# A change to a kernel

A Trainium2 kernel in raw Bass. Each change is traced through the code before it is run; then its result is given, and at the end why.

## The inputs

From the reference program:

~~~python
D_MODEL = 2048
BATCH = 1
SEQ = 256
DEPTH = 2
HEAD_DIM = 128
A_HEADS = 6
A_HALF = HEAD_DIM // 2
A_WIDTH = A_HEADS * HEAD_DIM
B_HEADS = 6
B_WIDTH = B_HEADS * HEAD_DIM
B_Q_RANK = 512
B_KV_RANK = 256
IDX_HEADS = 16
IDX_DIM = 64
TOPK_MAX = 256
C_GROUPS = 4
C_GROUP_DIM = 128
C_WIDTH = C_GROUPS * C_GROUP_DIM
CHUNK = 128
MIX_WIDTH = A_WIDTH + B_WIDTH + C_WIDTH
IN_SIZES = (A_WIDTH, A_WIDTH, A_WIDTH, B_Q_RANK, B_KV_RANK, IDX_DIM, IDX_HEADS, C_WIDTH, C_WIDTH)
IN_COLS = sum(IN_SIZES)
MEM_LEN = 256
X_HEADS = 4
X_DIM = 128
FFN_HIDDEN = ((-(-8 * D_MODEL // 3) + 255) // 256) * 256
REL_BUCKETS = 32
REL_MAX_DIST = 128
REL_HEADS = A_HEADS + B_HEADS
Q_BLOCK = 128
EPS = 1e-6
DEPTH_2 = 1
HEAD_DIM_2 = 64
N_Q_HEADS = D_MODEL // 128
N_KV_HEADS = 4
Q_PER_KV = N_Q_HEADS // N_KV_HEADS
ATTN_W = N_Q_HEADS * HEAD_DIM_2
KV_W = N_KV_HEADS * HEAD_DIM_2
WINDOW = 128
BLOCK = 128
SSM_W = D_MODEL // 2
GROUP = 16
N_GROUPS = SSM_W // GROUP
STATE = 64
NORM_EPS = 1e-6
def setup_inputs(seed=0):
    out = dict(first_inputs(seed))
    for name, value in second_inputs(seed + 1).items():
        if name != "x":
            out[name + "_2"] = value
    return out
def setup_inputs(seed=0):
    import zlib
    import numpy as np
    out = dict(_drawn_inputs(seed))
    spreads = {}
    factors = {'c_ln_g': 2.932,
     'c_ln_b': 6.368,
     'norm_w_2': 8.0,
     'q_norm_w_2': 8.0,
     'k_norm_w_2': 8.0,
     'sinks_2': 8.0,
     'A_re_2': 64.0,
     'A_im_2': 64.0,
     'log_dt_2': 64.0,
     'B_re_2': 64.0,
     'B_im_2': 64.0,
     'C_re_2': 64.0,
     'C_im_2': 64.0,
     'b_glu_2': 53.093}
    for name, (base, spread) in spreads.items():
        noise = np.random.default_rng([zlib.crc32(name.encode()), seed]).standard_normal(out[name].shape)
        drawn = base * np.exp(spread * noise) if base else spread * noise
        out[name] = __import__('jax').numpy.asarray(drawn.astype(out[name].dtype))
    for name, factor in factors.items():
        out[name] = (out[name] * factor).astype(out[name].dtype)
    return out
~~~

## The kernel

This version passes the check below. Parts that the changes do not touch are left out, as marked.

~~~python
import math
from contextlib import ExitStack
import concourse.bass as bass
import numpy as np
from concourse import mybir
F32 = mybir.dt.float32
F32R = mybir.dt.float32r
ALU = mybir.AluOpType
ACT = mybir.ActivationFunctionType
AX = mybir.AxisListType
P = 128
D = 2048
KD = D // P
T = 256
NT = T // P
L = 2
# ... lines 17 to 19 left out
FF = 5632
# ... lines 21 to 23 left out
KU = 2
W = 512
SLOTS = 4
# ... lines 27 to 30 left out
        self.name, self.kchunks, self.width, self.form = name, kchunks, width, form
        self.unit, self.index = unit, index
        self.ku = KU * W // width if name in PACKED else KU
        self.units = kchunks // self.ku
        self.parity, self.turn = index % 2, index // 2
        self.end = unit + self.units
        self.blocks = width // P
def plan(specs):
    groups, unit = {}, 0
    for n, (name, kchunks, width, form) in enumerate(specs):
        groups[name] = Group(name, kchunks, width, form, unit, n)
# ... lines 42 to 44 left out
NJ = FF // W
START = [(f"mem_{a}{l}", KD, W, form) for l in range(L) for a, form in (("k", "C"), ("v", "T"))]
MG, MU = plan(START)
LAYER = [("cq", KD, W, "T"), ("ckv", KD, 336, "T"), ("qk0", KD, W, "C"), ("qi0", 4, W, "C"), ("uv1", 2, 256, "T"),
# ... lines 49 to 59 left out
LG, LU = plan(LAYER)
LN = len(LAYER)
NARROW = {g.unit + n: g.width for g in LG.values() if g.name not in PACKED and g.width < W for n in range(g.units)}
SECOND = [("q0", KD, W, "T"), ("q1", KD, W, "T"), ("kv", KD, W, "T"), ("u0", KD, W, "C"), ("u1", KD, W, "C")]
# ... lines 64 to 73 left out
SG, SU = plan(SECOND)
# ... lines 75 to 79 left out
    units = [("unit", g, n) for g in groups for n in range(g.units)]
# ... lines 81 to 87 left out
MIX_ORDER = (2, 0, 1, 3)
# ... lines 89 to 100 left out
    for tag, at, pitch, late in (("b", ends["uk1"] + 2, 2.7, (1, 2, 3, 4)),
                                 ("a", ends["va1"] - 2.4, 2, (1, 1.35, 2.35, 3.35))):
# ... lines 103 to 135 left out
LTP = numbered(LTURNS)
NTP = len(LTP)
NCT = 8
# ... lines 139 to 176 left out
STP = numbered(STURNS + ([] if len(STURNS) % 2 == 0 else ["end"]))
# ... lines 178 to 185 left out
class Pos:
    def __init__(self, layer, turn=None):
        self.layer, self.turn = layer, turn
    def n(self, kind, count):
        per, step, before = COUNTS[kind] if isinstance(kind, str) else (kind, 0, 0)
        if self.layer is None:
            return count
        value = self.layer * per + (before + count)
        return value if self.turn is None or not step else self.turn * step + value
# ... lines 195 to 205 left out
SC, _at = {}, 0
for _name, _n in [("norm_w", KD), ("mem_g", L * KD), ("q_w", 1), ("k_w", 1), ("b_glu", KD), ("skip", NCT),
                  ("A_re", 32), ("A_im", 32), ("log_dt", 32), ("halves", 2)]:
    SC[_name] = slice(_at, _at + _n)
    _at += _n
NSC = _at
TOEP = 384
NQ = 16
def build(nc, stream, x, mem, params, rows, post_g, sparams, sinks, onehot, rel, b_rows, c_pack, out,
          toep_scratch, mem_scratch, turn_scratch, map_scratch, b_scratch, u_scratch):
    ctx = ExitStack()
    with ctx:
        place = [nc.sbuf_base + (-nc.sbuf_base) % 512]
        base = place[0]
        ctx.enter_context(nc.sbuf_tensor("arena", [P, (nc.sbuf_usable_end - base) // 4 - 16], F32))
# ... lines 221 to 228 left out
        hi = [sb(f"hi{s}", [P, KU, W], F32R) for s in range(SLOTS)]
        lo = [sb(f"lo{s}", [P, KU, W], F32R) for s in range(SLOTS)]
        h = sb("h", [P, NT, D])
        x_at = place[0]
        xh = sb("xh", [P, KD, T], F32R)
        xl = sb("xl", [P, KD, T], F32R)
# ... lines 235 to 248 left out
        spar = sb("spar", [P, NSC])
# ... lines 250 to 266 left out
        cq = sb("cq", [P, NT, W])
# ... lines 268 to 347 left out
        acc = [ctx.enter_context(nc.psum_tensor(f"acc{n}", [P, NT, W], F32)) for n in range(2)]
        tp = [ctx.enter_context(nc.psum_tensor(f"tp{n}", [P, 4, T], F32)) for n in range(2)]
        accC = [a[:, :, :].rearrange("p a (b t) -> p (a b) t", t=T) for a in acc]
        def sem(name):
            return ctx.enter_context(nc.semaphore(name))
        raw_loaded = [sem(f"raw_loaded{s}") for s in range(SLOTS)]
        hi_done = sem("hi_done")
        split_done = sem("split_done")
        unit_used = sem("unit_used")
        acc_read = [sem(f"acc_read{n}") for n in range(2)]
        tp_full = sem("tp_full")
        tp_read = [sem(f"tp_read{n}") for n in range(2)]
# ... lines 360 to 376 left out
        par_loaded = sem("par_loaded")
# ... lines 378 to 381 left out
        h_quads = sem("h_quads")
# ... lines 383 to 385 left out
        out_squares = sem("out_squares")
        first_tile = sem("first_tile")
        out_sums = sem("out_sums")
# ... lines 389 to 394 stand in the diff
        y_taken = sem("y_taken")
        first_squares = sem("first_squares")
        rs_spread = sem("rs_spread")
# ... lines 398 to 427 left out
        par2_loaded = sem("par2_loaded")
# ... lines 429 to 495 left out
        def part_of(slot, g, k):
            if g.name in PACKED:
                return flat(slot)[:, k * g.width:(k + 1) * g.width]
            return slot[:, k, 0:g.width]
        def width_of(pos, u):
            return NARROW.get(u, W) if pos.layer in range(L) else W
        def pcol(name, n=0):
            return par[:, PC[name].start + n:PC[name].start + n + 1]
# ... lines 504 to 506 left out
        def see_turn(eng, pos, turn):
            eng.wait_ge(tp_full, pos.n("turn", turn + 1))
            return tp[turn % 2]
# ... lines 510 to 545 left out
        def _(sp):
# ... lines 547 to 561 left out
        def _(pe):
            def product(pos, g, a_h, a_l, only=None, quad_ready=None, unit_ready=None, also_read=None):
                a = (accC if g.form == "C" else acc)[g.parity]
                for n in range(g.units) if only is None else (only,):
                    if n == 0:
                        pe.wait_ge(acc_read[g.parity], pos.n("acc", g.turn + 1))
                        if also_read is not None:
                            also_read()
                    if unit_ready is not None:
                        unit_ready(n)
                    if quad_ready is not None and n % 2 == 0:
                        quad_ready(n // 2)
                    s = (g.unit + n) % SLOTS
                    pe.wait_ge(split_done, pos.n("unit", g.unit + n + 1 + SLOTS))
                    for k in range(g.ku):
                        c = n * g.ku + k
                        first, final = c == 0, c == g.kchunks - 1
                        high, low = part_of(hi[s], g, k), part_of(lo[s], g, k)
                        if g.form == "T":
                            for t in range(NT):
                                o = a[:, t, 0:g.width]
                                ah, al = a_h[:, c, t * P:(t + 1) * P], a_l[:, c, t * P:(t + 1) * P]
                                nc.tensor.matmul(o, ah, high, start=first, stop=False)
                                nc.tensor.matmul(o, ah, low, start=False, stop=False)
                                last = nc.tensor.matmul(o, al, high, start=False, stop=final)
                        else:
                            for b in range(g.blocks):
                                o = a[:, b, :]
                                wh, wl = hi[s][:, k, b * P:(b + 1) * P], lo[s][:, k, b * P:(b + 1) * P]
                                nc.tensor.matmul(o, wh, a_h[:, c, :], start=first and b % 2 == 0, stop=False,
                                                 skip_group_check=True)
                                nc.tensor.matmul(o, wh, a_l[:, c, :], start=False, stop=False, skip_group_check=True)
                                last = nc.tensor.matmul(o, wl, a_h[:, c, :], start=False, stop=final,
                                                        skip_group_check=True)
                    last.then_inc(unit_used, 1)
            def last_product(pos, g, a_h, a_l, also_read=None):
                early = g.units - 2
# ... lines 599 to 601 left out
                for t in range(NT):
                    for n in range(early, g.units):
                        if n == 0 and t == 0:
                            pe.wait_ge(acc_read[g.parity], pos.n("acc", g.turn + 1))
# ... lines 606 to 608 left out
                        if t == 0:
                            pe.wait_ge(split_done, pos.n("unit", g.unit + n + 1 + SLOTS))
                        for k in range(KU):
                            c = n * KU + k
                            ah, al = a_h[:, c, t * P:(t + 1) * P], a_l[:, c, t * P:(t + 1) * P]
# ... lines 614 to 617 left out
                        if t == NT - 1:
                            last.then_inc(unit_used, 1)
                    if t == 0:
                        last.then_inc(first_tile, 1)
            def transposes(pos, turn, blocks, begins=True, ends=True):
# ... lines 623 to 625 left out
                if ends:
                    last.then_inc(tp_full, 1)
            def norm(pos, k, tag, turns):
# ... lines 629 to 641 left out
            def raw_norm(pos, k, tag, turns):
                def tile(o, q, t):
                    for c in range(4):
                        last = nc.tensor.transpose(o[:, c, t * P:(t + 1) * P],
                                                   h[:, t, (4 * q + c) * P:(4 * q + c + 1) * P], ident[:, :])
                    return last
                def quad(q):
                    o = take_turn(pe, pos, turns[f"{tag}{q}"])
                    for t in range(NT):
                        pe.wait_ge(h_quads, pos.n(24, 8 * k + 2 * q + t + 1))
# ... lines 652 to 672 stand in the diff
                    if n == 3:
                        last_product(pos, LG[f"{tag}{n}"], a_h, a_l, also_read=squared)
                    else:
                        product(pos, LG[f"{tag}{n}"], a_h, a_l, quad_ready=None if n else quad_ready,
                                also_read=squared)
            pe.sem_inc(unit_used, SLOTS)
            pe.wait_ge(const_ready, 1)
            pos = Pos(None)
            def mem_quad(q):
# ... lines 682 to 687 left out
                last.then_inc(tp_full, 1)
            def mem_ready(n):
# ... lines 690 to 692 left out
                if n == 2:
                    pe.wait_ge(start_loaded, 32)
                    pe.wait_ge(acc_read[1], 1)
# ... lines 696 to 703 left out
            for n in range(MG["mem_v0"].units):
                product(pos, MG["mem_v0"], xh, xl, only=n)
                if n == 4:
                    pe.wait_ge(mem_spread, 1)
                    for t in range(NT):
                        transposes(pos, MTP[f"rsb{t}"], [(0, 0, rs_wide[:, t, :])])
            for n in range(MG["mem_k1"].units):
                product(pos, MG["mem_k1"], xh, xl, only=n, quad_ready=lambda q: pe.wait_ge(mem_split, q + 1))
# ... lines 712 to 724 stand in the diff
                            product(pos, g, cqh, cql, only=n)
                        else:
                            product(pos, g, ckh, ckl, only=n)
# ... lines 728 to 738 left out
                    elif step == "ix":
# ... lines 740 to 749 left out
                        last.then_inc(tp_full, 1)
                    elif step == "bL":
# ... lines 752 to 761 left out
                        last.then_inc(tp_full, 1)
                    elif step == "aL":
# ... lines 764 to 774 left out
                        last.then_inc(tp_full, 1)
# ... lines 776 to 780 left out
                    elif step == "bV":
# ... lines 782 to 791 left out
                        last.then_inc(tp_full, 1)
                    elif step == "aV":
# ... lines 794 to 806 left out
                        last.then_inc(tp_full, 1)
# ... lines 808 to 813 left out
                    elif step == "c":
# ... lines 815 to 817 left out
                        for t in range(NT):
                            for g in range(4):
                                w = PC["c_w"].start + g * P
                                last = nc.tensor.matmul(o[:, g, t * P:(t + 1) * P], cv[:, t, g * P:(g + 1) * P],
# ... lines 822 to 828 stand in the diff
                for i in range(NT):
                    o = take_turn(pe, pos, LTP[f"xL{i}"])
                    for hd in range(HX):
# ... lines 832 to 835 left out
                    last.then_inc(tp_full, 1)
                values = acc[LG["xq"].parity]
                for i in range(NT):
# ... lines 839 to 847 left out
                    last.then_inc(tp_full, 1)
                for i in range(NT):
# ... lines 850 to 852 left out
                            for b in range(NT):
                                last = nc.tensor.matmul(values[:, i, hd * P:(hd + 1) * P], vm[:, b, hd * P:(hd + 1) * P],
                                                        xz[i][:, hd, b * P:(b + 1) * P], start=b == 0, stop=b == 1)
# ... lines 856 to 862 stand in the diff
                                                   for c in range(4) for t in range(NT)])
                def down(pos, j):
                    after_turn(pe, pos, LTP[f"h{j}"])
                    for n in range(4):
                        if n == 3 and j == NJ - 2:
                            across(pos, NJ - 1)
                        product(pos, LG[f"down{j}_{n}"], hTh, hTl)
                def hidden(pos, j):
                    product(pos, LG[f"gate{j}"], xh, xl)
# ... lines 872 to 878 stand in the diff
                        hidden(Pos(layer, turn), j)
                for j in (NJ - 2, NJ - 1):
                    hidden(pos, j)
                after_turn(pe, pos, LTP[f"h{NJ - 1}"])
                for n in range(3):
# ... lines 884 to 891 stand in the diff
                transposes(pos, STP[f"rsb{t}"], [(0, 0, rs_wide2[:, t, :])])
            product(pos, SG["kv"], xh, xl)
            for step, *at in SMIX:
                if step == "unit":
                    g, n = at
                    if g is SG["ap0"] and n == 0:
# ... lines 898 to 909 left out
                elif step == "wL":
# ... lines 911 to 920 left out
                    last.then_inc(tp_full, 1)
# ... lines 922 to 926 left out
                elif step == "wV":
# ... lines 928 to 937 left out
                    last.then_inc(tp_full, 1)
# ... lines 939 to 986 left out
            def before(self, pos, g, n, limit):
                while self.next < min(g.unit + n + 1 + self.LEAD, limit):
                    self.split(pos, self.next)
                    self.next += 1
# ... lines 991 to 993 left out
        def _(act):
            def split(pos, u):
                s = u % SLOTS
                act.wait_ge(raw_loaded[s], pos.n("raw", 16 * (u // SLOTS + 1)))
                act.wait_ge(unit_used, pos.n("unit", u + 1))
                w = width_of(pos, u)
                nc.scalar.activation(hi[s][:, :, 0:w], raw[s][:, :, 0:w], ACT.Copy).then_inc(hi_done, 1)
            units = Splitter(split)
            def copy_group(pos, g, out, func=ACT.Copy):
# ... lines 1003 to 1005 left out
                nc.scalar.activation(out, a, func).then_inc(acc_read[g.parity], 1)
            def scaled_group(pos, g, out, func=ACT.Copy):
# ... lines 1008 to 1011 left out
                last.then_inc(acc_read[g.parity], 1)
# ... lines 1013 to 1019 left out
            def across_high(pos, tag, turns, gain, g):
                for q in range(4):
                    if q >= 2:
                        units.before(pos, g, 2 * q - 4, g.end)
                    o = see_turn(act, pos, turns[f"{tag}{q}"])
                    for c in range(4):
                        last = nc.scalar.activation(xh[:, 4 * q + c, :], o[:, c, :], ACT.Copy, scale=gain(4 * q + c))
                    last.then_inc(x_hi, 1)
            def norm(pos, k, tag, turns, gain, src, g):
# ... lines 1029 to 1037 stand in the diff
                        if c % 2:
                            last.then_inc(x_pair, 1)
                squares_in(pos, h, k)
            def squares_out(pos, branch, groups, added=False):
                for n, g in enumerate(groups):
                    a = acc[g.parity]
                    if n == 3:
                        units.before(pos, g, g.units + (not added) - units.LEAD, LU + SLOTS)
                        act.wait_ge(first_tile, pos.n(3, branch + 1))
# ... lines 1047 to 1054 left out
                    for t in range(NT):
# ... lines 1056 to 1063 left out
                        elif not added and n < 3 and t == 1:
                            hold(act, y_taken, pos.n(6, 3 * branch + n + 1), passed)
                        act.drain()
                        last = nc.scalar.activation(junk[:, 0:W], y[:, t, n * W:(n + 1) * W] if added else a[:, t, :],
                                                    ACT.Square, scale=D ** -0.5, accum_out=pss[:, t, n:n + 1])
                        if n == 3:
                            last.then_inc(out_squares, 1)
                        elif not added and t == 0:
# ... lines 1072 to 1078 stand in the diff
                for c in range(heads):
                    z = lg[k % 2][:, c, 0:S]
                    last = nc.scalar.activation(z, z, ACT.Exp, bias=nmx[k % 2][:, c:c + 1],
                                                accum_out=sm[k % 2][:, c:c + 1])
                last.then_inc(exp_ready, 1)
            act.dma_start(spar[:, :], sparams).then_inc(par2_loaded, 16)
# ... lines 1085 to 1089 left out
            act.wait_ge(par2_loaded, 16)
            mem_g = lambda l, c: spar[:, SC["mem_g"].start + l * KD + c:SC["mem_g"].start + l * KD + c + 1]
            for q in range(4):
                units.before(pos, MG["mem_k0"], (-3, -2, -1, 1)[q], MU)
                if q == 3:
                    act.wait_ge(toep_full, 1)
                    nc.scalar.activation(toep[:, :], acc[1][0:12, 0, 0:TOEP], ACT.Copy).then_inc(toep_copied, 1)
# ... lines 1097 to 1108 left out
            for q in range(4):
# ... lines 1110 to 1113 left out
                act.wait_ge(unit_used, g.unit + 2 * q + 2 + SLOTS)
# ... lines 1115 to 1117 left out
            def mem_values(l):
# ... lines 1119 to 1122 left out
                for t in range(NT):
                    last = nc.scalar.activation(memkv[:, l, 1, t * W:(t + 1) * W], a[:, t, :], ACT.Copy,
                                                scale=rs[:, t:t + 1])
                last.then_inc(acc_read[g.parity], 1)
            mem_values(0)
            units.before(pos, MG["mem_k1"], 1, MU)
            nc.scalar.activation(sw[:, 0, :], spar[:, SC["log_dt"]], ACT.Exp).then_inc(ssm_exp, 1)
# ... lines 1130 to 1140 left out
            for layer in range(L):
# ... lines 1142 to 1147 left out
                for step, *at in MIX:
# ... lines 1149 to 1195 left out
                    elif step == "ix":
# ... lines 1197 to 1202 left out
                        nc.scalar.activation(lg[n % 2][:, :, 0:P * (i + 1)], o[:, :, 0:P * (i + 1)], ACT.Relu,
                                             scale=float(64 ** -0.5)).then_inc(tp_read[LTP[f"ix{i}_{b}"] % 2], 1)
# ... lines 1205 to 1312 left out
                else:
                    act.dma_start(craw[:, :, :, :].rearrange("p m s w -> p (m s w)"), c_pack).then_inc(craw_loaded, 16)
                    for j in range(1, NJ):
# ... lines 1316 to 1321 left out
                        if makes:
                            if c == 0:
                                act.wait_ge(maps_made, 1)
                            for half in range(2):
                                units.before(pos, LG[f"gate{j}"], 2 * half, LU + SLOTS)
                                act.drain()
                                for b in range(2 * half, 2 * half + 2):
                                    n = 4 * c + b
                                    nc.scalar.activation(turn_a[:, b, :], iota[:, :], ACT.Copy, scale=ssm[:, 3, n:n + 1])
                                    last = nc.scalar.activation(turn_b[:, b, :], iota[:, :], ACT.Identity,
                                                                scale=ssm[:, 5, n:n + 1], bias=round_)
# ... lines 1333 to 1412 left out
            for step, *at in SMIX:
# ... lines 1414 to 1442 left out
                elif step == "head_turns":
                    for n in range(2):
                        o = see_turn(act, pos, STP[f"tq{n}"])
                        for m in range(2):
                            rows_ = slice(64 * m, 64 * m + 64)
                            last = nc.scalar.activation(QP[rows_, 4 * n:4 * n + 4, m, :], o[rows_, :, :], ACT.Copy,
                                                        scale=q_w[rows_, :])
# ... lines 1450 to 1491 left out
                elif step == "b_spread":
# ... lines 1493 to 1495 left out
                    for q in range(2):
                        at_ = SC["halves"].start + q
                        last = nc.scalar.activation(wide[:, :, 64 * q:64 * q + 64], b_part[:, :, :], ACT.Copy,
                                                    scale=spar[0:96, at_:at_ + 1])
# ... lines 1500 to 1524 left out
            for n in range(2):
# ... lines 1526 to 1533 left out
                last.then_inc(acc_read[g.parity], 1)
# ... lines 1535 to 1547 left out
        def _(dve):
            def split(pos, u):
                s = u % SLOTS
                dve.wait_ge(hi_done, pos.n("unit", u + 1))
                w = width_of(pos, u)
                nc.vector.tensor_tensor(lo[s][:, :, 0:w], raw[s][:, :, 0:w], hi[s][:, :, 0:w].bitcast(F32),
                                        ALU.subtract).then_inc(split_done, 1)
            units = Splitter(split)
            def norm(pos, k, tag, turns, gain, src, g, keep=None):
                for t in range(NT):
                    dve.wait_ge(in_roots, pos.n("norm", NT * k + t + 1))
# ... lines 1559 to 1561 left out
                for q in range(4):
                    if q >= 2:
                        units.before(pos, g, 2 * q - 4, g.end)
                    dve.wait_ge(x_hi, pos.n("hi", HIS.get(f"{tag}{q}", q) + 1))
                    o = tp[turns[f"{tag}{q}"] % 2]
                    if keep is not None:
                        nc.vector.tensor_copy(keep[:, 4 * q:4 * q + 4, :], o[:, :, :])
                    for c in range(4):
                        last = nc.vector.scalar_tensor_tensor(xl[:, 4 * q + c, :], o[:, c, :], gain(4 * q + c),
                                                              xh[:, 4 * q + c, :].bitcast(F32), ALU.mult, ALU.subtract)
# ... lines 1572 to 1578 stand in the diff
                    dve.drain()
                    nc.vector.tensor_scalar(psum_, psum_, EPS, None, ALU.add).then_inc(out_sums, 1)
                for n, g in enumerate(groups):
                    if n == 3:
                        if not add:
                            units.before(pos, g, g.units + 1 - units.LEAD, LU + SLOTS)
# ... lines 1585 to 1597 left out
                    if not add and n < 3:
                        nc.vector.tensor_tensor(part[:, 1, :], a[:, 1, :], row_gain, ALU.mult).then_inc(y_taken, 1)
                        dve.wait_ge(first_squares, pos.n(6, 3 * k + n + 1))
                        nc.vector.tensor_tensor(part[:, 0, :], a[:, 0, :], row_gain, ALU.mult)\
                          .then_inc(acc_read[g.parity], 1)
                    elif not add:
# ... lines 1604 to 1609 left out
                        nc.vector.tensor_tensor(part[:, 1, :], a[:, 1, :], row_gain, ALU.mult)\
                          .then_inc(acc_read[g.parity], 1)
                    elif n < 2:
                        nc.vector.tensor_tensor(part, part, a[:, :, :], ALU.add).then_inc(acc_read[g.parity], 1)
                        dve.wait_ge(out_squares, pos.n(15, 5 * k + n + 1))
                        nc.vector.tensor_tensor(part, part, gains(n), ALU.mult)
                    elif n == 2:
                        nc.vector.tensor_tensor(part[:, 0, :], part[:, 0, :], a[:, 0, :], ALU.add).then_inc(y_third, 1)
                        nc.vector.tensor_tensor(part[:, 1, :], part[:, 1, :], a[:, 1, :], ALU.add)\
                          .then_inc(acc_read[g.parity], 1)
                    else:
                        nc.vector.tensor_tensor(part[:, 0, :], part[:, 0, :], a[:, 0, :], ALU.add).then_inc(y_half, 1)
                        first_sums()
                        units.before(pos, g, g.units - units.LEAD, LU + SLOTS)
                        see_group(dve, pos, g)
                        nc.vector.tensor_tensor(part[:, 1, :], part[:, 1, :], a[:, 1, :], ALU.add).then_inc(y_half, 1)
# ... lines 1626 to 1633 stand in the diff
                for q in (0, 1):
                    cols = slice(q * W, (q + 1) * W)
                    nc.vector.scalar_tensor_tensor(h[:, t, cols], y[:, t, cols], prs[:, t:t + 1], h[:, t, cols],
# ... lines 1637 to 1652 stand in the diff
                            dve.wait_ge(x_pair, pos.n(24, 8 * k + 2 * q + c // 2 + 1))
                        last = nc.vector.scalar_tensor_tensor(xl[:, 4 * q + c, :], o[:, c, :], gain(4 * q + c),
                                                              xh[:, 4 * q + c, :].bitcast(F32), ALU.mult, ALU.subtract)
# ... lines 1656 to 1664 stand in the diff
                nc.vector.tensor_scalar(nmx[k % 2][:, 0:heads], mx[k % 2][:, 0:heads], -scale, None, ALU.mult)\
                  .then_inc(max_ready, 1)
            dve.sem_inc(split_done, SLOTS)
            for n in range(2):
                dve.sem_inc(acc_read[n], 1)
                dve.sem_inc(tp_read[n], 1)
            pos = Pos(None)
            dve.wait_ge(par2_loaded, 16)
            mem_g = lambda l, c: spar[:, SC["mem_g"].start + l * KD + c:SC["mem_g"].start + l * KD + c + 1]
            units.before(pos, MG["mem_k0"], -3, MU)
            for q in range(4):
# ... lines 1676 to 1684 left out
                nc.vector.tensor_copy(memT[:, 4 * q:4 * q + 4, :], o[:, :, :])\
                  .then_inc(tp_read[MTP[f"mem{q}"] % 2], 1)
# ... lines 1687 to 1689 left out
            def mem_keys(l):
                g = MG[f"mem_k{l}"]
                a = see_group(dve, pos, g)
                nc.vector.tensor_tensor(memkv[:, l, 0, :].rearrange("p (b t) -> p b t", t=T), a[:, :, :],
                                        rsb[:, :].unsqueeze(1).to_broadcast([P, 4, T]), ALU.mult)\
                  .then_inc(acc_read[g.parity], 1)
            for q in range(4):
# ... lines 1697 to 1702 left out
                if q == 2:
                    for t in range(NT):
                        o = see_turn(dve, pos, MTP[f"rsb{t}"])
                        nc.vector.tensor_copy(rsb[:, t * P:(t + 1) * P], o[:, 0, 0:P])\
                          .then_inc(tp_read[MTP[f"rsb{t}"] % 2], 1)
# ... lines 1708 to 1760 left out
            for layer in range(L):
# ... lines 1762 to 1773 left out
                for step, *at in MIX:
# ... lines 1775 to 1940 left out
                    elif step == "out" and at[0] == "cu":
                        a = see_group(dve, pos, LG["cu"])
                        nc.vector.tensor_tensor(lg[0][:, :, :], a[:, :, :], rsb[:, :].unsqueeze(1).to_broadcast([P, 4, T]),
                                                ALU.mult).then_inc(acc_read[LG["cu"].parity], 1)
# ... lines 1945 to 1961 left out
                dve.wait_ge(in_roots, pos.n("norm", 2 * NT))
# ... lines 1963 to 1993 left out
                x_rows(1, 1)
                for i in range(NT):
                    dve.wait_ge(x_hi, pos.n("hi", HIS[f"xV{i}"] + 1))
# ... lines 1997 to 2003 stand in the diff
                    o = tp[LTP[f"h{j}"] % 2]
                    high, low = (h2h, h2l) if j == NJ - 1 else (hTh, hTl)
                    nc.vector.tensor_tensor(low[:, :, :], o[:, :, :], high[:, :, :].bitcast(F32), ALU.subtract)\
                      .then_inc(tp_read[LTP[f"h{j}"] % 2], 1)
                def gate(pos, j):
                    g = LG[f"up{j}"]
                    units.ahead(pos, g)
                    if j == 0:
                        nc.vector.memset(y[:, :, :], 0.0)
                        dve.wait_ge(in_roots, pos.n("norm", 3 * NT))
# ... lines 2014 to 2018 left out
                    last.then_inc(acc_read[g.parity], 1)
                    dve.drain().then_inc(gated, 1)
                def down(pos, j):
                    for n in range(4):
# ... lines 2023 to 2032 left out
                        nc.vector.tensor_tensor(y[:, :, n * W:(n + 1) * W], y[:, :, n * W:(n + 1) * W], a[:, :, :],
                                                ALU.add).then_inc(acc_read[g.parity], 1)
# ... lines 2035 to 2047 left out
                else:
                    def make_maps(part):
                        gain = [ssm[:, 1 + m, :].unsqueeze(2).to_broadcast([P, 4 * NCT, 32]) for m in range(2)]
# ... lines 2051 to 2064 left out
                    for j in range(1, NJ):
# ... lines 2066 to 2087 left out
                        if j == NJ - 1:
                            units.before(pos, LG[f"up{j}"], 4, LU + SLOTS)
                            dve.wait_ge(b_high, 1)
                            nc.vector.tensor_tensor(b_half[1][:, :], b_raw[:, :], b_half[0][:, :].bitcast(F32), ALU.subtract)\
# ... lines 2092 to 2098 stand in the diff
                units.ahead(pos, SG[name], SU)
            dve.wait_ge(par2_loaded, 16)
            raw_norm(pos, 0, "norm", STP, lambda c: spar[:, SC["norm_w"].start + c:SC["norm_w"].start + c + 1], SG["q0"],
                     add=True)
            units.before(pos, SG["q0"], 7, SU)
            dve.wait_ge(in_roots, pos.n("norm", NT))
# ... lines 2105 to 2117 left out
            for t in range(NT):
                o = see_turn(dve, pos, STP[f"rsb{t}"])
                nc.vector.tensor_copy(rsb2[:, t * P:(t + 1) * P], o[:, 0, 0:P]).then_inc(tp_read[STP[f"rsb{t}"] % 2], 1)
            ahead("kv")
            after_group(dve, pos, SG["kv"])
            def by_rows(name, out):
                g = SG[name]
                a = see_group(dve, pos, g)
                return nc.vector.tensor_tensor(out, a[:, :, :], rsb2[:, :].unsqueeze(1).to_broadcast([P, 4, T]),
                                               ALU.mult).then_inc(acc_read[g.parity], 1)
# ... lines 2128 to 2330 left out
        def _(pool):
# ... lines 2332 to 2358 left out
            for layer in range(L):
# ... lines 2360 to 2368 left out
                def norm(k):
# ... lines 2370 to 2455 left out
def units_of(w, group):
    w = np.asarray(w)
    k, width = w.shape
# ... lines 2459 to 2464 left out
def layer_blocks(a, l):
# ... lines 2466 to 2478 left out
    xo = a["x_wo"][l].reshape(W, D)
    for n in range(4):
        rows = a["w_out"][l].reshape(4, D // 4, D)[list(MIX_ORDER)].reshape(D, D)
# ... lines 2482 to 2505 left out
    for names, width in ((["q0", "q1"], 1024), (["kv"], W), (["ag0", "ag1"], 1024), (["u0", "u1"], 1024),
                         (["z0", "z1"], 1024), ([f"ga{n}" for n in range(4)], D), ([f"gs{n}" for n in range(4)], D)):
# ... lines 2508 to 2518 left out
    cols = {"norm_w": columns(a["norm_w_2"]), "mem_g": columns(a["mem_g"]), "q_w": np.tile(a["q_norm_w_2"], 2)[:, None],
            "k_w": np.tile(a["k_norm_w_2"], 2)[:, None], "b_glu": columns(a["b_glu_2"]),
            "skip": columns(a["D_skip_2"]), "A_re": state(a["A_re_2"]), "A_im": state(a["A_im_2"]),
            "log_dt": state(np.repeat(a["log_dt_2"], 64)),
            "halves": np.tile(np.repeat(np.eye(2, dtype=np.float32), 16, axis=0), (4, 1))}
# ... lines 2524 to 2571 left out
~~~

## The check

Each version is built for the chip and then run in the instruction-level simulator with its race detector on. The run must end, and the outputs must be finite and agree with the reference within bounds. A version can fail by a data race, a semaphore race, a deadlock, NaN or inf, wrong values, a read of memory that it has not written, or a refusal by the build. The simulator fills memory that was never written with NaN and refuses most reads of bytes that still belong to an earlier tile.

## Change 1, to the kernel above

~~~diff
--- before.py
+++ after.py
@@ -389,6 +389,9 @@
         out_roots = sem("out_roots")
         x_hi = sem("x_hi")
         x_pair = sem("x_pair")
+        x_first = sem("x_first")
+        x_early = sem("x_early")
+        x_tile = sem("x_tile")
         x_half = sem("x_half")
         y_half = sem("y_half")
         y_third = sem("y_third")
@@ -652,21 +655,50 @@
                         last = tile(o, q, t)
                     last.then_inc(tp_full, 1)
                 both = [take_turn(pe, pos, turns[f"{tag}{q}"]) for q in (0, 1)]
-                for t in range(NT):
+                early = k != 1
+                def first_quads(t):
                     for q in (0, 1):
                         pe.wait_ge(h_quads, pos.n(24, 8 * k + 2 * t + q + 1))
                         last = tile(both[q], q, t)
                         if t == NT - 1:
                             last.then_inc(tp_full, 1)
+                        elif early:
+                            last.then_inc(x_first, 1)
+                first_quads(0)
+                if not early:
+                    first_quads(1)
                 def unit_ready(n):
                     q = n // 2
                     if n % 2 == 0:
                         pe.wait_ge(x_half, pos.n(12, 4 * k + q + 1))
                     else:
                         after_turn(pe, pos, turns[f"{tag}{q}"])
-                        if q < 2:
+                        if early and q in (1, 2):
+                            quad(q + 1)
+                        elif not early and q < 2:
                             quad(q + 2)
-                return unit_ready
+                def first_units(g):
+                    a = acc[g.parity]
+                    pe.wait_ge(acc_read[g.parity], pos.n("acc", g.turn + 1))
+                    for t, n in ((0, 0), (0, 1), (1, 0), (1, 1)):
+                        s = (g.unit + n) % SLOTS
+                        if t == 0:
+                            pe.wait_ge(x_tile, pos.n(8, 4 * (k // 2) + n + 1))
+                            pe.wait_ge(split_done, pos.n("unit", g.unit + n + 1 + SLOTS))
+                        else:
+                            unit_ready(n)
+                        for j in range(g.ku):
+                            c = n * g.ku + j
+                            high, low = part_of(hi[s], g, j), part_of(lo[s], g, j)
+                            ah, al = xh[:, c, t * P:(t + 1) * P], xl[:, c, t * P:(t + 1) * P]
+                            nc.tensor.matmul(a[:, t, 0:g.width], ah, high, start=c == 0, stop=False)
+                            nc.tensor.matmul(a[:, t, 0:g.width], ah, low, start=False, stop=False)
+                            last = nc.tensor.matmul(a[:, t, 0:g.width], al, high, start=False, stop=False)
+                        if t == NT - 1:
+                            last.then_inc(unit_used, 1)
+                        elif n == 0:
+                            first_quads(1)
+                return unit_ready, first_units
             def branch_products(pos, k, tag, a_h, a_l, quad_ready=None):
                 for n in range(4):
                     squared = None if n < 2 else (lambda: pe.wait_ge(out_squares, pos.n(15, 5 * k + n - 1)))
@@ -712,13 +744,16 @@
             product(pos, MG["mem_v1"], xh, xl)
             for layer in range(L):
                 pos = Pos(layer)
-                ready = raw_norm(pos, 0, "pre", LTP)
+                ready, first_units = raw_norm(pos, 0, "pre", LTP)
+                first_units(LG["cq"])
                 for step, *at in MIX:
                     if step == "unit":
                         g, n = at
                         if g is LG["qi0"] and n == 0:
                             after_turn(pe, pos, LTP["bq"])
                             after_turn(pe, pos, LTP["bkv"])
+                        if g is LG["cq"] and n < 2:
+                            continue
                         if g.kchunks == KD:
                             product(pos, g, xh, xl, only=n, unit_ready=ready if g is LG["cq"] else None)
                         elif g.kchunks == 4:
@@ -822,7 +857,7 @@
                                                         par[:, w:w + P], start=True, stop=True)
                         last.then_inc(tp_full, 1)
                 branch_products(pos, 0, "wo", xh, xl, lambda q: pe.wait_ge(mix_split, pos.n(4, q + 1)))
-                ready = raw_norm(pos, 1, "xpre", LTP)
+                ready, _ = raw_norm(pos, 1, "xpre", LTP)
                 product(pos, LG["xq"], xh, xl, unit_ready=ready)
                 after_group(pe, pos, LG["xq"])
                 pe.wait_ge(memkv_loaded, pos.n(32, 32))
@@ -856,7 +891,8 @@
                     last.then_inc(x_values, 1)
                 pe.wait_ge(x_split, pos.n(2, 2))
                 branch_products(pos, 1, "xo", cqh, cql)
-                ready = raw_norm(pos, 2, "fpre", LTP)
+                ready, first_units = raw_norm(pos, 2, "fpre", LTP)
+                first_units(LG["gate0"])
                 def across(pos, j):
                     pe.wait_ge(gated, pos.n("gated", j + 1))
                     transposes(pos, LTP[f"h{j}"], [(c, t, hm[j % 2][:, t, c * P:(c + 1) * P])
@@ -872,7 +908,8 @@
                     across(pos, j - 1)
                     product(pos, LG[f"up{j}"], xh, xl)
                     down(pos, j - 1)
-                product(pos, LG["gate0"], xh, xl, unit_ready=ready)
+                for n in range(2, LG["gate0"].units):
+                    product(pos, LG["gate0"], xh, xl, only=n, unit_ready=ready)
                 product(pos, LG["up0"], xh, xl)
                 with pe.Fori(0, (NJ - 1) // 2 - 1) as turn:
                     for j in (1, 2):
@@ -884,8 +921,10 @@
                     product(pos, LG[f"down{NJ - 1}_{n}"], h2h, h2l)
                 last_product(pos, LG[f"down{NJ - 1}_3"], h2h, h2l)
             pos = Pos(L)
-            ready = raw_norm(pos, 0, "norm", STP)
-            product(pos, SG["q0"], xh, xl, unit_ready=ready)
+            ready, first_units = raw_norm(pos, 0, "norm", STP)
+            first_units(SG["q0"])
+            for n in range(2, SG["q0"].units):
+                product(pos, SG["q0"], xh, xl, only=n, unit_ready=ready)
             product(pos, SG["q1"], xh, xl)
             pe.wait_ge(rs_spread, pos.n(1, 1))
             for t in range(NT):
@@ -1029,9 +1068,26 @@
                 squares_in(pos, src, k)
                 across_high(pos, tag, turns, gain, g)
             def raw_norm(pos, k, tag, turns, gain, g):
-                for q in range(4):
+                early = k != 1
+                def first_tile_high(q, t):
+                    o = tp[turns[f"{tag}{q}"] % 2]
+                    rows = slice(t * P, (t + 1) * P)
+                    for c in range(4):
+                        last = nc.scalar.activation(xh[:, 4 * q + c, rows], o[:, c, rows], ACT.Copy, scale=gain(4 * q + c))
+                        if c % 2:
+                            last.then_inc(x_pair if t else x_early, 1)
+                if early:
+                    for q in (0, 1):
+                        act.wait_ge(x_first, pos.n(4, 2 * (k // 2) + q + 1))
+                        first_tile_high(q, 0)
+                    units.before(pos, g, -1, g.end)
+                    for q in (0, 1):
+                        see_turn(act, pos, turns[f"{tag}{q}"])
+                        first_tile_high(q, 1)
+                    units.before(pos, g, 1, g.end)
+                for q in range(2 if early else 0, 4):
                     if q:
-                        units.before(pos, g, 2 * q - 2, g.end)
+                        units.before(pos, g, 2 * q - 2 - early, g.end)
                     o = see_turn(act, pos, turns[f"{tag}{q}"])
                     for c in range(4):
                         last = nc.scalar.activation(xh[:, 4 * q + c, :], o[:, c, :], ACT.Copy, scale=gain(4 * q + c))
@@ -1072,7 +1128,7 @@
                             last.then_inc(first_squares, 1)
                     if n < 3:
                         last.then_inc(out_squares, 1)
-                units.before(pos, groups[3], groups[3].units, LU + SLOTS)
+                units.before(pos, groups[3], groups[3].units - (2 if branch else 0), LU + SLOTS)
             def exps(pos, n, k, heads):
                 S = P * (PAIRS[k][0] + 1)
                 act.wait_ge(max_ready, n)
@@ -1572,7 +1628,7 @@
                     last.then_inc(tp_read[turns[f"{tag}{q}"] % 2], 1)
             def gains(n):
                 return gpost[:, n * W:(n + 1) * W].unsqueeze(1).to_broadcast([P, NT, W])
-            def branch_out(pos, k, groups, add=False):
+            def branch_out(pos, k, groups, add=False, then=None):
                 def first_sums():
                     dve.wait_ge(out_squares, pos.n(15, 5 * k + 3))
                     nc.vector.tensor_reduce(psum_, pss[:, :, 0:3], AX.X, ALU.add)
@@ -1626,8 +1682,9 @@
                         dve.drain().then_inc(acc_read[g.parity], 1)
                         dve.wait_ge(out_roots, pos.n(6, 2 * k + 1))
                         add_tile(0)
-                        late = y[:, :, 2 * W:3 * W]
-                        nc.vector.tensor_tensor(late, late, gains(2), ALU.mult)
+                if k:
+                    units.before(pos, groups[3], groups[3].units - 2, LU + SLOTS)
+                    then()
                 dve.drain()
                 dve.wait_ge(out_roots, pos.n(6, 2 * k + 2))
             def add_tile(t):
@@ -1637,16 +1694,42 @@
                                                    ALU.mult, ALU.add).then_inc(h_quads, 1)
             def add_quad(q, add=False):
                 cols = slice(q * W, (q + 1) * W)
-                if q == 3 and add:
+                if add:
                     nc.vector.tensor_tensor(y[:, :, cols], y[:, :, cols], gains(q), ALU.mult)
                     dve.drain()
                 for t in range(NT):
                     nc.vector.scalar_tensor_tensor(h[:, t, cols], y[:, t, cols], prs[:, t:t + 1], h[:, t, cols],
                                                    ALU.mult, ALU.add).then_inc(h_quads, 1)
+            def first_tile_low(pos, k, tag, turns, gain, q, t):
+                o = tp[turns[f"{tag}{q}"] % 2]
+                rows = slice(t * P, (t + 1) * P)
+                for c in range(4):
+                    if c % 2 == 0 and t == 0:
+                        dve.wait_ge(x_early, pos.n(8, 4 * (k // 2) + 2 * q + c // 2 + 1))
+                    elif c % 2 == 0:
+                        dve.wait_ge(x_pair, pos.n(24, 8 * k + 2 * q + c // 2 + 1))
+                    last = nc.vector.scalar_tensor_tensor(xl[:, 4 * q + c, rows], o[:, c, rows], gain(4 * q + c),
+                                                          xh[:, 4 * q + c, rows].bitcast(F32), ALU.mult, ALU.subtract)
+                    if c % 2 and t == 0:
+                        last.then_inc(x_tile, 1)
+                    elif c == 1:
+                        last.then_inc(x_half, 1)
+                if t == NT - 1:
+                    last.then_inc(tp_read[turns[f"{tag}{q}"] % 2], 1)
             def raw_norm(pos, k, tag, turns, gain, g, sums=True, add=False):
                 if sums:
                     add_tile(1)
-                for q in range(4):
+                elif k != 1:
+                    first_tile_low(pos, k, tag, turns, gain, 0, 0)
+                if k != 1:
+                    first_tile_low(pos, k, tag, turns, gain, 1, 0)
+                    for q in (0, 1):
+                        first_tile_low(pos, k, tag, turns, gain, q, 1)
+                    units.before(pos, g, -1, g.end)
+                    if sums:
+                        add_quad(2, add)
+                    units.before(pos, g, 1, g.end)
+                for q in range(0 if k == 1 else 2, 4):
                     o = tp[turns[f"{tag}{q}"] % 2]
                     for c in range(4):
                         if c % 2 == 0:
@@ -1656,9 +1739,13 @@
                         if c == 1:
                             last.then_inc(x_half, 1)
                     last.then_inc(tp_read[turns[f"{tag}{q}"] % 2], 1)
-                    if sums and q < 2:
+                    if k != 1 and q == 2:
+                        units.before(pos, g, 2, g.end)
+                        if sums:
+                            add_quad(3, add)
+                    if k == 1 and q < 2:
                         add_quad(q + 2, add)
-                    units.before(pos, g, 2 * q, g.end)
+                    units.before(pos, g, 2 * q - (k != 1), g.end)
             def maxima(k, src, heads, S, scale):
                 nc.vector.tensor_reduce(mx[k % 2][:, 0:heads], src, AX.X, ALU.max)
                 dve.drain()
@@ -1997,7 +2084,8 @@
                     nc.vector.tensor_tensor(cql[:, :, i * P:(i + 1) * P],
                                             acc[LG["xq"].parity][:, i, :].rearrange("p (a b) -> p a b", b=P),
                                             cqh[:, :, i * P:(i + 1) * P].bitcast(F32), ALU.subtract).then_inc(x_split, 1)
-                branch_out(pos, 1, [LG[f"xo{n}"] for n in range(4)])
+                branch_out(pos, 1, [LG[f"xo{n}"] for n in range(4)],
+                           then=lambda: first_tile_low(pos, 2, "fpre", LTP, lambda c: pcol("f_pre_g", c), 0, 0))
                 raw_norm(pos, 2, "fpre", LTP, lambda c: pcol("f_pre_g", c), LG["gate0"])
                 def across(pos, j):
                     dve.wait_ge(x_hi, pos.n("hi", HIS[f"h{j}"] + 1))
@@ -2092,7 +2180,15 @@
                               .then_inc(b_low, 1)
                         gate(pos, j)
                         down(pos, j - 1)
-                branch_out(pos, 2, [LG[f"down{NJ - 1}_{n}"] for n in range(4)], add=True)
+                def next_tile_low():
+                    if layer + 1 < L:
+                        dve.wait_ge(par_loaded, Pos(layer + 1).n(32, 32))
+                        first_tile_low(Pos(layer + 1), 0, "pre", LTP, lambda c: pcol("mix_pre_g", c), 0, 0)
+                    else:
+                        dve.wait_ge(par2_loaded, 16)
+                        first_tile_low(Pos(L), 0, "norm", STP,
+                                       lambda c: spar[:, SC["norm_w"].start + c:SC["norm_w"].start + c + 1], 0, 0)
+                branch_out(pos, 2, [LG[f"down{NJ - 1}_{n}"] for n in range(4)], add=True, then=next_tile_low)
                 units.new_layer()
             pos = Pos(L)
             def ahead(name):
~~~

### Trace

1. Hunks in order.
   - New semaphores `x_first`, `x_early`, `x_tile`.
   - PE `raw_norm`: for `early = k != 1`, quads 0 and 1 are transposed a row tile at a time. `first_units` runs units 0 and 1 of the next group per tile. Quads 2 and 3 move to units 3 and 5.
   - PE callers: `cq`, `gate0` and `q0` start with `first_units`, and their later units go through `product`. `xq` keeps the old path.
   - ACT `raw_norm`: `first_tile_high` writes halves of `xh` from `tp`. The `squares_out` tail splits two units fewer when `branch` is nonzero.
   - DVE: `branch_out(..., then=)`; the early gain product of `y` quad 2 moves into `add_quad`; `first_tile_low` writes halves of `xl`; `raw_norm` is reordered; `next_tile_low` waits for the next parameters.

2. Counts. Early norms have k = 0 and 2, so k//2 = 0 and 1. `x_first` rises once for q 0 and once for q 1: 2 per norm, 4 per layer, matching `pos.n(4, 2 * (k // 2) + q + 1)`. `x_early` rises at c = 1 and 3 for two quads: 4 per norm, 8 per layer, matching `pos.n(8, ...)`. `x_tile` also rises 4 times per norm. Unit 0 (chunks 0, 1) waits for 1 and unit 1 (chunks 2, 3) for 2, which are the two pairs of q 0. `x_pair` still gets 2 per quad, because t = 0 goes to `x_early`; k = 1 keeps 8, so 24 per layer holds. `x_half` gets one per quad, since only t = 1 raises it. The counts agree.

3. Accumulation. `first_units` writes `a[:, 0, :]` and `a[:, 1, :]`, each 512 fp32 = 2 KiB, one bank. Each tile has `start=c == 0`, so chunk 0 starts each bank and the rest add. Units 2 onward have c at least 4, so no second start. `unit_used` rises once per unit, at t = 1. Sound.

4. Does the schedule lock? PE does unit 0 tile 0, `first_quads(1)`, unit 1 tile 0, then both at tile 1. DVE does `first_tile_low(q=0, t=0)` in `then`, then `add_tile(1)`, which raises `h_quads` to 8k+3 and 8k+4. PE's transposes for t = 1 need only these. ACT then gets `tp_full` and writes tile 1; DVE follows through `x_pair`. Unit 2 needs `x_half` for q 1, already delivered; unit 3 issues quad 2 after `h_quads` 8k+5 and 8k+6 from `add_quad(2)`. Unit 5 issues quad 3 after `add_quad(3)`, which DVE does after the low parts of quad 2. No cycle appears. `LEAD` and the next parameters' load are left out, so those two points cannot be settled.

5. Values. The removed `late` product scaled quad 2 of `y`; `add_quad` now scales both quads 2 and 3 when `add`, with a drain before use. Each is scaled once. `xh` and `xl` are written early only for k = 0 and 2: after a branch the products finishing then use `cqh`/`cql` (xo) and `h2h`/`h2l` (last down), and in layer 0 `mem_v1`, which reads `xh` and `xl`, stands on PE ahead of the transposes that raise `x_first`, so no operand is overwritten. k = 1 follows wo, which reads `xh`, and is excluded.

6. PSUM layout of the turns. `tp` is `[P, 4, T]` fp32: 4 KiB, two banks. Chunks 0 and 1 share one bank, chunks 2 and 3 the other. Both row tiles of a chunk lie in the same bank, at columns 0:128 and 128:256. The Trainium skill's PSUM page says that two engines on one bank and quadrant must not access it together, even at disjoint columns, and that two readers collide as well. Printed code respects this elsewhere: ACT squares `a[:, 1, :]` only after `y_taken`, and DVE takes `a[:, 0, :]` only after `first_squares`, though both only read.

7. Before the change both tiles of quads 0 and 1 were transposed before `tp_full`, so no reader was in the bank while PE wrote. Now ACT and DVE read tile 0 before PE writes tile 1. What holds PE back for q = 0? After a branch, `then()` runs `first_tile_low(..., 0, 0)`, which waits for both `x_early` pairs, and DVE only afterwards reaches `add_tile(1)`. PE waits for `h_quads` 8k+3 from that. So with `sums` the q = 0 reads are ordered before PE's write.

8. What holds PE back for q = 1? PE's only wait is `pe.wait_ge(h_quads, pos.n(24, 8 * k + 2 * t + q + 1))` = 8k+4, raised by the second instruction of `add_tile(1)`. In DVE's program:
   `add_tile(1)`
   then
   `first_tile_low(pos, k, tag, turns, gain, 1, 0)`.
   The read of quad 1 tile 0 comes after the increment that releases PE. PE then runs `tile(both[1], 1, 1)` into columns 128:256 of the two banks from which DVE reads columns 0:128. PE's other wait, `x_tile` at 4*(k//2)+1, was met by the first pair of quad 0. Nothing waits for the third and fourth `x_tile` increments of that norm in time.

9. Can ACT's side or timing shield it? ACT's `first_tile_high(1, 0)` waits only for `x_first`; nothing on PE waits for its `x_early` before tile 1 either. DVE starts quad 1's four reads directly after the instruction that raises 8k+4, while PE, having finished or finishing quad 0's four transposes, writes the same banks. The overlap is likely in time as well as unordered.

10. The same gap on reads: once PE raises `tp_full` for quad 1, ACT runs `first_tile_high(1, 1)` on those banks without waiting for DVE's tile 0 reads. `x_pair` orders DVE behind ACT for tile 1, but nothing orders ACT behind DVE for tile 0.

11. The call with `sums=False` has no `add_tile(1)` in front. There PE issues `first_quads(1)` after `x_tile` 1, when only chunks 0 and 1 of quad 0 have been read low; chunks 2 and 3 in the second bank may still be in use. The source of `h_quads` for that call is left out, so this case is possible only.

12. Weighing: counts, values, accumulation and printed waits close. The fault is the PSUM bank sharing of quad 1: PE's tile 1 transposes against DVE's (and ACT's) tile 0 reads, ordered by no wait. The columns are disjoint, so a checker by bytes alone would not see it; the check counts bank conflicts as races, and the handshakes of step 6 fit that. The forecast is a data race as a PSUM bank conflict, first met at an early norm.

Verdict before the run: it fails with a data race (chance of passing: 32 in 100).

### Result

The version failed with a data race.

~~~text
PsumBankConflict: PSUM bank conflict (core 0): PE WRITE(tp0) and the earlier Activation READ(tp0) both use PSUM bank 5, partitions 0-31, and nothing orders them: the earlier instruction is Activation instruction #92 and engine PE is only synchronized with Activation instructions through #90.
Prior Instruction I-14381 : ACT Activation out=[dt.float32r@xh_62_set+768:[[4096, 128], [1, 128]]] in=[dt.float32@tp0_set+768:[[1024, 128], [1, 128]], 0, dt.float32@par_66_set+3:[[569, 128], [1, 1]], 0] func=ActivationFunctionType.Copy  update:S[x_early]++1
Current Instruction I-971 :  PE Matmult out=[dt.float32@tp0_set+640:[[1024, 128], [1, 128]]] in=[dt.float32@ident_70_set:[[128, 128], [1, 128]], dt.float32@h_61_set+2304:[[4096, 128], [1, 128]]] start_tensor_calc=True stop_tensor_calc=True is_transpose=True tile_size=(128, 128) tile_position=(0, 0) 
~~~

## Trying a fix

Step 11: `tp0_set+640` is PE's tile 1, chunk 2; Activation #92 reads chunk 3, tile 0. `x_tile` 1 covers only the first pair, through #90. Before tile 1, PE must await both pairs: count 2 for quad 0, 4 for quad 1, which also mends steps 8 and 10.

~~~diff
--- before.py
+++ after.py
@@ -660,4 +660,6 @@
                     for q in (0, 1):
                         pe.wait_ge(h_quads, pos.n(24, 8 * k + 2 * t + q + 1))
+                        if early and t == NT - 1:
+                            pe.wait_ge(x_tile, pos.n(8, 4 * (k // 2) + 2 * q + 2))
                         last = tile(both[q], q, t)
                         if t == NT - 1:
~~~

DVE raises `x_tile` only after `x_early`, so the new waits order PE behind both engines' tile 0 reads, and `tp_full` carries that order to ACT. DVE's quad 1 tile 0 work follows `add_tile(1)` and needs no tile 1 transpose, so no cycle appears. The run stopped early; the parameter wait in `next_tile_low`, `LEAD` and the other left-out lines may hide a later fault. Chance of passing: 77 in 100.

The patched version deadlocked.

~~~text
DeadlockException: Deadlock detected!
simulate(): machine quiescent with 32 timeline(s) still parked — deadlock:
  core 0 I-1096: parked on DeviceAcquire { device: Engine { engine: PE, component: WAIT_STAGE }, role: OTHER, parts: DeviceParts { mask: 65535, mode: 0 } }
  core 0 I-1096: parked on SemWait { wait: SyncWait { sync_type: semaphore, id: 105, ant_name: Some("split_done"), wait_mode: sem_ge_imm, wait_value: Some(44), wait_reg: None }, receive_overhead_ns: 29 }
  core 0 I-1097: parked on DeviceAcquire { device: Engine { engine: PE, component: WAIT_STAGE }, role: OTHER, parts: DeviceParts { mask: 65535, mode: 0 } }
  core 0 I-1098: parked on DeviceAcquire { device: Engine { engine: PE, component: WAIT_STAGE }, role: OTHER, parts: DeviceParts { mask: 65535, mode: 0 } }
[cut]
~~~

### A second try, on top of the first

The bank conflict is gone; a deadlock that it hid shows. PE waits for `split_done` 44: `SLOTS` 4, 32 memory units, then eight units, so this is unit 7 of `cq`. PE has passed `after_turn` for quad 3, so ACT and DVE have read it. DVE's closing `units.before` needs ACT's `hi_done` for unit 7. ACT's last call was `before(4)` and is now `2 * q - 2 - early` = 3. `LEAD` is left out; likely it is 3, so the bound falls from 8 to 7 and ACT goes on without that split. ACT must split every unit of the group before it leaves `raw_norm`. A call after the loop serves `cq`, `gate0` and `q0` alike and leaves the earlier pacing as the change set it. The list of parked timelines is cut.

~~~diff
--- before.py
+++ after.py
@@ -1096,4 +1096,5 @@
                         if c % 2:
                             last.then_inc(x_pair, 1)
+                units.before(pos, g, g.units - 1, g.end)
                 squares_in(pos, h, k)
             def squares_out(pos, branch, groups, added=False):
~~~

Unit 7 reuses the slot of unit 3, and PE finishes unit 3 with quad 1 and splits already made, so ACT's new call can end. DVE then splits unit 7 and PE ends `cq`. For k = 1 the bound was already met and the call does nothing. The limit `g.end` keeps the counts. Later norms, `next_tile_low` and its parameter wait are still unrun and could hold another fault. Chance of passing: 72 in 100.

The patched version passed the check.

The pass confirms both mends together. The `x_tile` wait had already cleared the conflict, and the split call turned the deadlock into a pass; the quad 1 wait was never tested alone. It cures both faults, though no chip ran it. Unit 1's tile 0 products now stand behind quad 1's wait. The second cause, and the claim that the call does nothing for k = 1, rest on the left-out `LEAD`.

The first try's "follows `add_tile(1)`" holds only where `sums` is true; with `sums=False` DVE reads quad 1 tile 0 directly after quad 0 tile 0, which needs no tile 1 transpose either. The second try's "before it leaves `raw_norm`" asks for more than is needed: ACT must split unit 7 before it waits for anything that PE or DVE does only after that unit.

## Why change 1 failed

The deciding rule is the message's bank rule, and the Trainium skill's PSUM page agrees: two engines on one bank and quadrant collide even at disjoint columns, with an error and wrong reads. Before the change both tiles were transposed before `tp_full`, so no reader was in the bank.

The second rule: a unit that PE waits for must be split by ACT before ACT waits for anything that lies beyond it. The old bound at the last quad likely reached the group's end.

A chip would be exposed whenever the accesses overlap; not run.

The trace in hindsight. The forecast was right. Step 6 gave the deciding rule; step 11 held the reported pair, but was ranked too low. Step 12 names the wrong quad for this failure in "The fault is the PSUM bank sharing of quad 1".

Step 7 holds where `then()` runs. Steps 8 to 10 find a further gap at quad 1, real in the code but not reported; the patched version closes it with the second quad's `x_tile` wait.

Step 11 rested on left-out `h_quads` lines for `sums=False`; the message settles that no order existed.

Step 12's "printed waits close" was too wide. Step 4 saw "No cycle" but left `LEAD` open, and the deadlock sat there: the lowered split bound of ACT's `raw_norm`. The two later runs fit a `LEAD` of 3, though the line itself is not shown.

To carry over. When a PSUM tile's transposes are split so that readers start on one half, check for each bank that the writer of the other half waits for every reader's last access. Check the first pass separately, where the usual predecessor is missing. When split bounds are lowered, check that each unit of the group is still split before the splitting engine waits for anything that comes only after that unit.
